# A change to a kernel

A Trainium2 kernel in Tile. Each change is traced through the code before it is run; then its result is given, and at the end why.

## The inputs

From the reference program:

~~~python
D_MODEL = 1024
BATCH = 1
SEQ = 1024
DEPTH = 1
N_HEADS = 16
HEAD_DIM = D_MODEL // N_HEADS
D_ATTN = N_HEADS * HEAD_DIM
BLOCK_Q = 128
SB_SCALE = HEAD_DIM ** -0.5
POOL_WINDOWS = (2, 4, 8, 16)
N_POOL_GROUPS = len(POOL_WINDOWS)
D_POOL = D_MODEL
POOL_GROUP_DIM = D_POOL // N_POOL_GROUPS
SPLITS = (D_ATTN, D_ATTN, D_ATTN, D_ATTN, D_POOL, D_POOL, D_MODEL, D_MODEL)
IN_COLS = sum(SPLITS)
EPS = 1e-6
kernel_name = "hybrid_stickbreak_pool_block"
_drawn_inputs = setup_inputs
def setup_inputs(seed: int = 0) -> dict:
    key = jax.random.key(seed)
    ks = jax.random.split(key, 13)
    f32 = jnp.float32
    nrm = lambda k, shape, s: jax.random.normal(k, shape, f32) * s
    return {
        "x": nrm(ks[0], (BATCH, SEQ, D_MODEL), 1.0),
        "c": nrm(ks[1], (BATCH, D_MODEL), 1.0),
        "norm_gain": 1.0 + nrm(ks[2], (DEPTH, D_MODEL), 0.05),
        "w_ada": nrm(ks[3], (DEPTH, D_MODEL, 3 * D_MODEL), 0.5 * D_MODEL ** -0.5),
        "b_ada": nrm(ks[4], (DEPTH, 3 * D_MODEL), 0.01),
        "w_in": nrm(ks[5], (DEPTH, D_MODEL, IN_COLS), D_MODEL ** -0.5),
        "pool_w": nrm(ks[6], (DEPTH, N_POOL_GROUPS, POOL_GROUP_DIM, POOL_GROUP_DIM), POOL_GROUP_DIM ** -0.5),
        "pool_scale": 1.0 + nrm(ks[7], (DEPTH, D_POOL), 0.1),
        "w_branch_a": nrm(ks[8], (DEPTH, D_ATTN, D_MODEL), D_ATTN ** -0.5),
        "w_branch_b": nrm(ks[9], (DEPTH, D_POOL, D_MODEL), D_POOL ** -0.5),
        "w_out": nrm(ks[10], (DEPTH, D_MODEL, D_MODEL), D_MODEL ** -0.5),
        "final_gain": 1.0 + nrm(ks[11], (D_MODEL,), 0.05),
    }
def setup_inputs(seed=0):
    import zlib
    import numpy as np
    out = dict(_drawn_inputs(seed))
    spreads = {}
    factors = {'norm_gain': 5.294, 'b_ada': 8.0, 'pool_scale': 5.329}
    for name, (base, spread) in spreads.items():
        noise = np.random.default_rng([zlib.crc32(name.encode()), seed]).standard_normal(out[name].shape)
        drawn = base * np.exp(spread * noise) if base else spread * noise
        out[name] = __import__('jax').numpy.asarray(drawn.astype(out[name].dtype))
    for name, factor in factors.items():
        out[name] = (out[name] * factor).astype(out[name].dtype)
    return out
~~~

## The kernel

This version passes the check below.

~~~python
from contextlib import ExitStack
from itertools import cycle
import concourse.bass as bass
import concourse.tile as tile
from concourse import mybir
from concourse._compat import with_exitstack
from concourse.masks import make_identity
F32 = mybir.dt.float32
F32R = mybir.dt.float32r
AF = mybir.ActivationFunctionType
ALU = mybir.AluOpType
PSUM = bass.MemoryType.PSUM
P = 128
D = 1024
S = 1024
KB = D // P
NP = 8
QUANTA = (70,) * 8
GATES = (0, 1, 2, 1, 2, 1, 1, 2)
HT_ORDER = ((0, 0), (0, 2), (1, 0), (1, 2), (0, 1), (0, 3), (1, 1), (1, 3))
LEAD = {0: 3, 1: 3, 2: 3, 3: 3}
NBE = (4, 4)
SHARE = (7,) * 8
DEPTH = 2
FIRST = (32, 30)
Z_TAGS = ("z",)
BANKS = {"pj": 2, "z": 2, "av": 2, "tr": 2}
NWT = 4
PLAIN = 8
LO_V = (1, 1, 1, 1, 1, 1, 1, 0)
LO_PB = (1, 1, 1, 1, 1, 1, 2, 2)
DIFFS = {1: 0, 4: 1, 7: 2, 10: 3}
HD = 64
LOAD_WO = (0, 0, 0, 1, 1, 2, 2, 2)
WHOLE, G2 = 2, 1
BUSY = 10
EPS = 1e-6
WINDOWS = (2, 4, 8, 16)
CQ, CK, CV, CZA, CU, CZB, CMA, CMB = (8 * i for i in range(8))
@with_exitstack
def block_kernel(ctx, tc, a, out):
    nc = tc.nc
    v, act, gp = nc.vector, nc.scalar, nc.gpsimd
    def pool(name, **kw):
        return tc.tile_pool(name=name, bufs=1, reuse_waits="tile", **kw)
    const = ctx.enter_context(pool("const"))
    big = ctx.enter_context(pool("big"))
    wts = ctx.enter_context(pool("wts"))
    dram = ctx.enter_context(tc.tile_pool(name="dram", bufs=1, space=bass.MemoryType.DRAM))
    psp = ctx.enter_context(tc.tile_pool(name="psp", bufs=2, space=PSUM))
    def bank(tag, name):
        return psp.tile([P, 512], F32, tag=tag, bufs=BANKS[tag], name=name)
    ga_d = dram.tile([NP, P, S], F32, name="ga_d")
    sa_d = dram.tile([KB, P, S], F32, name="sa_d")
    g_d = dram.tile([1, D], F32, name="g_d")
    v_d = dram.tile([NP, P, 8, 4 * HD], F32, name="v_d")
    sb_d = dram.tile([KB, P, S], F32, name="sb_d")
    pb_d = dram.tile([KB, P, S], F32, name="pb_d")
    u_d = dram.tile([KB, P, S], F32, name="u_d")
    wl_d = dram.tile([5 * KB, P, D], F32, name="wl_d")
    ident = const.tile([P, P], F32, name="ident")
    make_identity(nc, ident)
    ones = const.tile([P, P], F32, name="ones")
    gp.memset(ones, 1.0)
    mhalf = const.tile([P, 8], F32, name="mhalf")
    gp.memset(mhalf, -0.5)
    vecs = const.tile([P, 40], F32, name="vecs")
    nc.sync.dma_start(vecs, a["vecs"])
    c_v, gain_v, psc_v = vecs[:, 0:8], vecs[:, 8:16], vecs[:, 16:24]
    bada_v = vecs[:, 24:40]
    pinned = [False]
    def order(op):
        def issue(*args, **kw):
            ins = op(*args, **kw)
            if pinned[0]:
                tc.keep_in_program_order(ins)
        return issue
    mm = order(nc.tensor.matmul)
    def transpose(dst, src):
        order(nc.tensor.transpose)(dst, src, ident)
    def split(src, shape, pl, tag, bufs, hi_eng, lo_eng, name):
        hl = pl.tile([shape[0], 2] + list(shape[1:]), F32R, tag=tag, bufs=bufs, name=name)
        hi, lo = hl[:, 0], hl[:, 1]
        copy_to(hi_eng, hi, src)
        lo_eng.tensor_tensor(lo, src, hi.bitcast(F32), op=ALU.subtract)
        return hi, lo
    def copy_to(eng, dst, src):
        if eng is act:
            act.copy(dst, src)
        elif eng is gp:
            gp.tensor_scalar(dst, src, 1.0, 0.0, op0=ALU.mult, op1=ALU.add)
        else:
            v.tensor_copy(dst, src)
    def load_w(src, name, hi_eng, lo_eng):
        raw = wts.tile([P, KB, P], F32, tag="raw", bufs=2, name=name + "_raw")
        nc.sync.dma_start(raw.rearrange("p k c -> p (k c)"), src)
        return split(raw, [P, KB, P], wts, "whl", 2, hi_eng, lo_eng, name)
    tiles = []
    gates = [c + j for j in range(KB) for c in (CMA, CMB)]
    for p in range(NP):
        tiles += [CK + p, CQ + p] + [gates.pop(0) for _ in range(GATES[p])] + [CZA + p]
    tiles += gates
    early_lo = iter(range(PLAIN, len(tiles)))
    def make_lo(pl, n, tag=None):
        for _ in range(n):
            i = next(early_lo)
            if tag:
                raw, hi = (pl.tile([P, D], t_, tag=tag, bufs=5, name=f"l{i}_{n_}") for n_, t_ in (("raw", F32), ("hi", F32R)))
            else:
                raw = pl.tile([P, D], F32, tag="lraw", bufs=3, name=f"l{i}_raw")
                hi = pl.tile([P, D], F32R, tag="lhi", bufs=1, name=f"l{i}_hi")
            nc.sync.dma_start(raw, a["w_in"][tiles[i]])
            act.copy(hi, raw)
            v.tensor_sub(raw.bitcast(F32R), raw, hi.bitcast(F32))
            nc.sync.dma_start(wl_d[i], raw)
    def load_parts(i, name):
        if i < PLAIN:
            return load_w(a["w_in"][tiles[i]], name, act, gp)
        raw = wts.tile([P, KB, P], F32, tag="raw", bufs=2, name=name + "_raw")
        nc.sync.dma_start(raw.rearrange("p k c -> p (k c)"), a["w_in"][tiles[i]])
        hl = wts.tile([P, 2, KB, P], F32R, tag="whl", bufs=2, name=name)
        nc.sync.dma_start(hl[:, 1].rearrange("p k c -> p (k c)").bitcast(F32), wl_d[i])
        act.copy(hl[:, 0], raw)
        return hl[:, 0], hl[:, 1]
    def mm3(ps, whl, mhl, kbs, mov, first=True, last=True):
        (wh, wl), (mh, ml) = whl, mhl
        n = len(kbs)
        for i, kb in enumerate(kbs):
            for j, (w, m) in enumerate(((wh, mh), (wh, ml), (wl, mh))):
                mm(
                    ps, w[:, kb], mov(m, kb),
                    start=first and i == 0 and j == 0, stop=last and i == n - 1 and j == 2,
                )
    hT = big.tile([P, 2, KB, S], F32R, tag="hm", bufs=1, name="hT")
    h_hi, h_lo = hT[:, 0], hT[:, 1]
    def hmov(sh):
        return lambda m, kb: m[:, kb, sh * 512:sh * 512 + 512]
    def project(ct, name, use, he, le):
        whl = load_w(a["w_in"][ct], name, he, le)
        for sh in range(2):
            ps = bank("pj", f"{name}_{sh}")
            mm3(ps, whl, (h_hi, h_lo), range(KB), hmov(sh))
            use(sh, ps)
    def sigmoid_out(pl, bufs, dst, name):
        def use(sh, ps):
            sg = pl.tile([P, 512], F32, tag="sg", bufs=bufs, name=f"{name}_sg{sh}")
            tc.keep_in_program_order(act.activation(sg, ps, AF.Sigmoid))
            act.dma_start(dst[:, sh * 512:sh * 512 + 512], sg)
        return use
    def copy_out(pl, bufs, dst, name):
        def use(sh, ps):
            sg = pl.tile([P, 512], F32, tag="sg", bufs=bufs, name=f"{name}_sg{sh}")
            act.copy(sg, ps)
            act.dma_start(dst[:, sh * 512:sh * 512 + 512], sg)
        return use
    early = ExitStack()
    first = early.enter_context(pool("first", side="right"))
    with pool("init") as init:
        sig = const.tile([P, 8], F32, name="csig")
        act.activation(sig, c_v, AF.Sigmoid)
        sc = const.tile([P, 8], F32, name="csilu")
        v.tensor_mul(sc, c_v, sig)
        affb = const.tile([P, 8], F32, name="affb")
        v.scalar_tensor_tensor(affb, bada_v[:, 8:16], 1.0, gain_v, ALU.add, ALU.mult)
        crow = init.tile([P, D], F32, tag="vjunk", bufs=1, name="crow")[0:1]
        nc.sync.dma_start(crow, a["c_row"])
        scb = init.tile([P, D], F32, name="scb")
        idle = bank("av", "idle")
        for _ in range(BUSY):
            mm(idle[:, :P], ones, ident, start=True, stop=True)
        def spread():
            crows = [bank("tr", f"crow{hf}") for hf in range(2)]
            for hf in range(2):
                mm(crows[hf], ones[0:1, :], crow[:, hf * 512:hf * 512 + 512], start=True, stop=True)
            for hf in range(2):
                sigb = init.tile([P, 512], F32, tag="hf", bufs=2, name=f"sigb{hf}")
                order(act.activation)(sigb, crows[hf], AF.Sigmoid)
                order(v.tensor_mul)(scb[:, hf * 512:hf * 512 + 512], crows[hf], sigb)
        mods = init.tile([P, KB, 2], F32, name="mods")
        mod = [mods[:, kb] for kb in range(KB)]
        xe = [init.tile([P, D + 1], F32, name=f"x{sb}") for sb in range(4)]
        for x_ in xe:
            gp.memset(x_[:, D:], (EPS * D) ** 0.5)
        xs = [x_[:, :D] for x_ in xe]
        def load(dst, src):
            tc.keep_in_program_order(nc.sync.dma_start(dst, src))
        def load_x(sb):
            if sb in (4, 6):
                pr = init.tile([P, 2, D], F32, tag="wa", bufs=3, name=f"x{sb}")
                xs.extend([pr[:, 0], pr[:, 1]])
            load(xs[sb], a["x"][sb * P:(sb + 1) * P, :])
        stats = {}
        def square_x(sb):
            st = stats[sb] = init.tile([P, 4], F32, tag="st", bufs=4, name=f"st{sb}")
            junk = init.tile([P, D + 1], F32, tag="junk", bufs=1, name=f"junk{sb}")[:, :D + (sb < 4)]
            order(act.activation)(junk, xs[sb] if sb > 3 else xe[sb], AF.Square, scale=D ** -0.5, accum_out=st[:, 0:1])
            if sb > 3:
                gp.tensor_scalar(st[:, 0:1], st[:, 0:1], 1.0, EPS, op0=ALU.mult, op1=ALU.add)
            gp.tensor_tensor(st[:, 2:3], st[:, 0:1], mhalf[:, 0:1], op=ALU.pow)
        def scale_x(sb, cl=slice(0, D)):
            order(v.tensor_scalar_mul)(xs[sb][:, cl], xs[sb][:, cl], stats[sb][:, 2:3])
        was = {}
        def load_mod(kb, parts=(slice(0, 2),)):
            if kb not in was:
                was[kb] = init.tile([P, 2, D], F32, tag="wa", bufs=3, name=f"wa{kb}")
            for i in parts:
                load(was[kb][:, i].rearrange("p k c -> p (k c)"), a["w_mod"][kb][:, i.start * D:i.stop * D])
        accs_m = {}
        def modulation(kb, parts_=(0, 1)):
            wa = was[kb]
            if kb not in accs_m:
                accs_m[kb] = init.tile([P, 2], F32, tag="acc", bufs=2, name=f"acc{kb}")
            acc = accs_m[kb]
            for i in parts_:
                vj = init.tile([P, D], F32, tag="vjunk", bufs=1, name=f"mj{kb}_{i}")
                order(v.scalar_tensor_tensor)(vj, wa[:, i], 1.0, scb, ALU.mult, ALU.mult, accum_out=acc[:, i:i + 1])
                if kb == 0 and i == 0:
                    order(v.tensor_add)(mod[0][:, 0:1], acc[:, 0:1], bada_v[:, 0:1])
                elif kb == 0:
                    order(v.scalar_tensor_tensor)(mod[0][:, 1:2], acc[:, 1:2], gain_v[:, 0:1], affb[:, 0:1], ALU.mult, ALU.add)
                elif i == 0:
                    order(act.activation)(mod[kb][:, 0:1], acc[:, 0:1], AF.Identity, bias=bada_v[:, kb:kb + 1])
                else:
                    order(act.activation)(mod[kb][:, 1:2], acc[:, 1:2], AF.Identity, bias=affb[:, kb:kb + 1], scale=gain_v[:, kb:kb + 1])
            if parts_[-1] == 1:
                del was[kb]
        xts = {}
        def turn_x(sh, kb):
            pt = xts[sh, kb] = bank(("tr", "av")[kb % 2], f"xt{sh}_{kb}")
            for i in range(4):
                transpose(pt[:, i * P:(i + 1) * P], xs[4 * sh + i][:, kb * P:(kb + 1) * P])
        def make_h(sh, kb, lo_eng):
            hf = init.tile([P, 512], F32, tag="hf", bufs=2, name=f"hf{sh}_{kb}")
            order(act.activation)(hf, xts.pop((sh, kb)), AF.Identity, bias=mod[kb][:, 0:1], scale=mod[kb][:, 1:2])
            sl = slice(sh * 512, sh * 512 + 512)
            order(act.copy)(h_hi[:, kb, sl], hf)
            lows[kb] = hf
            if lo_eng:
                low_h(sh, kb, lo_eng)
        lows = {}
        def low_h(sh, kb, lo_eng):
            hf, sl = lows.pop(kb), slice(sh * 512, sh * 512 + 512)
            order(lo_eng.tensor_sub)(h_lo[:, kb, sl], hf, h_hi[:, kb, sl].bitcast(F32))
        NA = 6
        tags = ("pj", "pj", "z", "z", "av", "tr")
        wg, maps, halves = {}, {}, {}
        def load_map(g):
            maps[g] = init.tile([P, 2, 256], F32, tag="praw", bufs=2, name=f"praw{g}")
            load(maps[g], a["pool_w"][g].rearrange("(k p) d -> p k d", p=P))
        def load_half(g, hf, raw=None):
            if raw is None:
                raw = wts.tile([P, D], F32, tag="raw", bufs=2, name=f"wt{g}_{hf}_raw")
            load(raw, a["w_ut"][g, hf])
            halves[g, hf] = raw.rearrange("p (c k) -> p c k", c=2)
        def split_map(g):
            hl = init.tile([P, 2, 2, 256], F32R, tag="phl", bufs=1, name=f"phl{g}")
            order(act.copy)(hl[:, 0], maps[g])
            order(v.tensor_sub)(hl[:, 1], maps[g], hl[:, 0].bitcast(F32))
            maps[g] = hl
        def split_half(g, hf):
            raw = halves[g, hf]
            hl = halves[g, hf] = wts.tile([P, 2, 2, 512], F32R, tag="whl", bufs=2, name=f"wt{g}_{hf}")
            order(act.copy)(hl[:, 0], raw)
            order(v.tensor_sub)(hl[:, 1], raw, hl[:, 0].bitcast(F32))
        def mapped(g, q, tag):
            if g not in wg:
                wg[g] = first.tile([P, 2, KB, 256], F32R, tag="wg", bufs=4, name=f"wg{g}")
            ps = bank(tag, f"wm{g}_{q}")
            th, ml = halves[g, q // 2], maps[g]
            for e in range(2):
                ks = slice((2 * q + e) % 4 * P, (2 * q + e) % 4 * P + P)
                pairs = [(th[:, cb, ks], ml[:, cb]) for cb in range(2)] if g < WHOLE else [
                    (th[:, i, cb, ks], ml[:, j, cb]) for i, j in ((0, 0), (0, 1), (1, 0)) for cb in range(2)]
                for n, (l, r) in enumerate(pairs):
                    mm(ps[:, e * 256:e * 256 + 256], l, r, start=n == 0, stop=n == len(pairs) - 1)
            def out(which=(0, 1)):
                dst = wg[g][:, :, 2 * q:2 * q + 2].rearrange("p i k d -> p i (k d)")
                if 0 in which:
                    order(act.copy)(dst[:, 0], ps)
                if 1 in which:
                    order(v.tensor_sub)(dst[:, 1], ps, dst[:, 0].bitcast(F32))
            return out
        def parts(i):
            sl = slice(i % 2 * P, i % 2 * P + P)
            return wg[i // 2][:, 0, :, sl], wg[i // 2][:, 1, :, sl]
        use = [copy_out(first, 2, u_d[i], f"u{i}") for i in range(KB)]
        load_half(0, 0)
        load_map(0)
        load_half(0, 1)
        load_x(0)
        load_map(1)
        t1 = wts.tile([P, 2, KB * P], F32, tag="whl", bufs=2, name="wt1")
        load_half(1, 0, t1[:, 0])
        load_x(1)
        load_mod(0, [slice(0, 1)])
        load_x(2)
        load_mod(0, [slice(1, 2)])
        load_x(3)
        load_half(1, 1, t1[:, 1])
        load_mod(1)
        load_mod(2)
        pinned[0] = True
        hi, lo_ = (0,), (1,)
        m00 = mapped(0, 0, "pj")
        square_x(0)
        m00(hi)
        m00(lo_)
        m01 = mapped(0, 1, "pj")
        m01(hi)
        spread()
        scale_x(0)
        m01(lo_)
        m02 = mapped(0, 2, "z")
        square_x(1)
        m02()
        scale_x(1)
        m03 = mapped(0, 3, "z")
        modulation(0, (0,))
        m03()
        square_x(2)
        m10 = mapped(1, 0, "pj")
        m10(hi)
        m11 = mapped(1, 1, "pj")
        modulation(0, (1,))
        load_mod(3)
        load_map(2)
        for hf in range(2):
            load_half(2, hf)
        square_x(3)
        scale_x(2, slice(0, P))
        m10(lo_)
        m11(hi)
        scale_x(3, slice(0, P))
        m11(lo_)
        turn_x(0, 0)
        m12 = mapped(1, 2, "av")
        scale_x(2, slice(P, D))
        scale_x(3, slice(P, D))
        make_h(0, 0, None)
        m13 = mapped(1, 3, "tr")
        turn_x(0, 1)
        m12(hi)
        modulation(1)
        load_mod(4)
        low_h(0, 0, v)
        m13(hi)
        m12(lo_)
        make_h(0, 1, None)
        m13(lo_)
        whl = {i: parts(i) for i in range(4)}
        accs = [bank(tags[i], f"ua{i}") for i in range(4)]
        h = (h_hi, h_lo)
        sl = slice(0, 512)
        def cast(g, hf):
            raw = halves[g, hf]
            hl = halves[g, hf] = wts.tile([P, 2, 2, 512], F32R, tag="whl", bufs=2, name=f"wt{g}_{hf}")
            order(act.copy)(hl[:, 0], raw)
            return lambda: order(v.tensor_sub)(hl[:, 1], raw, hl[:, 0].bitcast(F32))
        def cast_map(g):
            raw = maps[g]
            hl = maps[g] = init.tile([P, 2, 2, 256], F32R, tag="phl", bufs=1, name=f"phl{g}")
            order(act.copy)(hl[:, 0], raw)
            return lambda: order(v.tensor_sub)(hl[:, 1], raw, hl[:, 0].bitcast(F32))
        def modulate(kb):
            modulation(kb)
            if kb + 3 < KB:
                load_mod(kb + 3)
        pend = {}
        for kb in range(KB):
            new = kb == 4
            if new:
                for i in (4, 5):
                    whl[i] = parts(i)
                    accs.append(bank(tags[i], f"ua{i}"))
            todo = [(i, k) for i in range(len(accs)) for k in range(0 if i > 3 and new else kb, kb + 1)]
            for n, (i, k) in enumerate(todo):
                mm(accs[i], whl[i][0][:, k], h_hi[:, k, sl], start=k == 0, stop=False)
                mm(accs[i], whl[i][1][:, k], h_hi[:, k, sl], start=False, stop=False)
            if kb + 2 < KB:
                turn_x(0, kb + 2)
            if kb == 2:
                pend["map"]()
                pend["a"]()
                low_h(0, 3, v)
                pend["b"] = cast(2, 1)
                m20, m21 = (mapped(2, q, ("av", "tr")[q]) for q in (0, 1))
                m20(hi)
                modulate(4)
                pend["b"]()
                m20(lo_)
                m21(hi)
                m21(lo_)
            elif kb + 2 < KB:
                modulate(kb + 2)
            if kb + 1 < KB and kb != 2:
                low_h(0, kb + 1, v)
            for i, k in todo:
                mm(accs[i], whl[i][0][:, k], h_lo[:, k, sl], start=False, stop=k == KB - 1)
            if kb == 1:
                pend["map"] = cast_map(2)
            if kb + 2 < KB:
                make_h(0, kb + 2, None)
            if kb == 1:
                pend["a"] = cast(2, 0)
            if kb == 3:
                m22, m23 = (mapped(2, q, ("av", "tr")[q % 2]) for q in (2, 3))
                m22()
                m23()
                load_map(3)
                for hf in range(2):
                    load_half(3, hf)
            if kb == KB - 2:
                for sb in range(4, 8):
                    load_x(sb)
                split_map(3)
                for hf in range(2):
                    split_half(3, hf)
                for sb in range(4, 8):
                    square_x(sb)
                    scale_x(sb)
        for q in range(4):
            mapped(3, q, ("av", "tr")[q % 2])()
        for i in (6, 7):
            whl[i] = parts(i)
        pinned[0] = False
        for i in range(NA):
            use[i](0, accs[i])
        for i in range(NA, KB):
            ps = bank("pj", f"u{i}_0")
            mm3(ps, whl[i], h, range(KB), hmov(0))
            use[i](0, ps)
        for kb in range(KB):
            turn_x(1, kb)
            make_h(1, kb, v)
    invn = const.tile([P, 16], F32, name="invn")
    for j in range(16):
        gp.memset(invn[:, j:j + 1], 1.0 / (16 - j))
    dhls = {}
    def make_d(j):
        win = WINDOWS[j // 2]
        u = dif.tile([P, S + 16], F32, tag="u", bufs=2, name=f"u{j}")
        v.memset(u[:, S:], 0.0)
        nc.sync.dma_start(u[:, :S], u_d[j])
        cur, n, step = u, S + 16, 1
        while step < win:
            nxt = dif.tile([P, S + 16], F32, tag="win", bufs=2, name=f"win{j}_{step}")
            n -= step
            v.tensor_add(nxt[:, :n], cur[:, :n], cur[:, step:step + n])
            cur, step = nxt, 2 * step
        t0 = S - win + 1
        d = dif.tile([P, S], F32, tag="d", bufs=5, name=f"d{j}")
        v.scalar_tensor_tensor(d[:, :t0], cur[:, :t0], 1.0 / win, u[:, :t0], ALU.mult, ALU.subtract)
        tl = dif.tile([P, 16], F32, tag="tl", bufs=2, name=f"tl{j}")
        v.tensor_mul(tl[:, :win - 1], cur[:, t0:S], invn[:, 16 - win + 1:])
        v.tensor_sub(d[:, t0:], tl[:, :win - 1], u[:, t0:S])
        dhls[j] = d
    with pool("vp") as vp:
        def load_wv(hf, k2):
            raw = wts.tile([P, 2, 512], F32, tag="raw", bufs=2, name=f"wv{hf}_{k2}_raw")
            nc.sync.dma_start(raw.rearrange("p k c -> p (k c)"), a["w_v"][hf, k2])
            return split(raw, [P, 2, 512], vp, "wv", 6, act, v, f"wv{hf}_{k2}")
        wv = [[load_wv(0, k2) for k2 in range(4)]]
        for i in reversed(range(KB)):
            ps = bank("pj", f"u{i}_1")
            mm3(ps, whl[i], h, range(KB), hmov(1))
            use[i](1, ps)
            make_lo(vp, 1)
        early.close()
        diffs = ExitStack()
        dif = diffs.enter_context(pool("dif", side="right"))
        for hf in range(2):
            if hf == 0:
                wv.append([load_wv(1, k2) for k2 in range(4)])
            for sb in range(8):
                ss = slice(sb * P, (sb + 1) * P)
                ps = bank("pj", f"v{sb}_{hf}")
                for kb in range(KB):
                    hh, hl = h_hi[:, kb, ss], h_lo[:, kb, ss]
                    wh, wl = (w[:, kb % 2] for w in wv[hf][kb // 2])
                    for n, (l, w) in enumerate(((hh, wh), (hh, wl), (hl, wh))):
                        mm(ps, l, w, start=kb == 0 and n == 0, stop=kb == KB - 1 and n == 2)
                vo = dif.tile([P, 8, 2, HD], F32R, tag="vo", bufs=3, name=f"vo{sb}_{hf}")
                pv = ps.rearrange("p (h d) -> p h d", d=HD)
                act.copy(vo[:, :, 0], pv)
                v.tensor_sub(vo[:, :, 1], pv, vo[:, :, 0].bitcast(F32))
                nc.sync.dma_start(
                    v_d[4 * hf:4 * hf + 4, :, sb].rearrange("n p c -> p n c"),
                    vo.rearrange("p (n h) i d -> p n (h i d)", h=2).bitcast(F32),
                )
                make_lo(vp, LO_V[sb])
                if 8 * hf + sb in DIFFS:
                    make_d(DIFFS[8 * hf + sb])
    with pool("pb") as pb:
        gb = pb.tile([P, 2, KB, S], F32R, name="gb")
        for j in range(KB):
            if j not in dhls:
                make_d(j)
            zs = [pb.tile([P, 512], F32, tag="zs", bufs=3, name=f"zs{j}_{sh}") for sh in range(2)]
            def silu(sh, ps):
                z, sl = zs[sh], slice(sh * 512, sh * 512 + 512)
                act.activation(z, ps, AF.Sigmoid)
                v.tensor_mul(z, ps, z)
                v.scalar_tensor_tensor(z, dhls[j][:, sl], psc_v[:, j:j + 1], z, ALU.mult, ALU.mult)
                act.copy(gb[:, 0, j, sl], z)
                v.tensor_sub(gb[:, 1, j, sl], z, gb[:, 0, j, sl].bitcast(F32))
            project(CZB + j, f"wzb{j}", silu, act, v)
            del dhls[j]
        gacc, bg = (dif.tile([P, S + 16], F32, tag="u", bufs=2, name=n)[:, :D] for n in ("gacc", "bg"))
        nc.sync.dma_start(bg, a["b_gate"].broadcast_to([P, D]))
        for j in range(KB):
            sm = [pb.tile([P, 512], F32, tag="zs", bufs=3, name=f"sm{j}_{sh}") for sh in range(2)]
            whl = load_w(a["w_branch_b"][j], f"wb{j}", v, gp)
            wg = wts.tile([P, D], F32, tag="raw", bufs=2, name=f"wg{j}")
            nc.sync.dma_start(wg, a["w_gate"][j * P:(j + 1) * P, :])
            if j == 0:
                v.tensor_scalar_mul(gacc, wg, sc[:, 0:1])
            else:
                v.scalar_tensor_tensor(gacc, wg, sc[:, j:j + 1], gacc, ALU.mult, ALU.add)
            for sh in range(2):
                ps = bank("pj", f"pb{j}_{sh}")
                mm3(ps, whl, (gb[:, 0], gb[:, 1]), range(KB), hmov(sh))
                act.copy(sm[sh], ps)
                nc.sync.dma_start(pb_d[j][:, sh * 512:sh * 512 + 512], sm[sh])
            make_lo(dif, LO_PB[j], "d")
        for hf in range(2):
            sl = slice(hf * 512, hf * 512 + 512)
            ps = bank("z", f"gate{hf}")
            mm(ps, ones, gacc[:, sl], start=True, stop=True)
            v.tensor_add(bg[:, sl], ps, bg[:, sl])
        nc.sync.dma_start(g_d, bg[0:1, :])
    diffs.close()
    logits = ExitStack()
    atz = logits.enter_context(pool("atz", side="right"))
    with pool("at") as at:
        pair = {}
        klz = [atz.tile([P, 2, S], F32R, name=f"kl{i}") for i in range(2)]
        for t_ in klz:
            for h in range(2):
                gp.memset(t_[64 * (1 - h):64 * (1 - h) + 64, h].bitcast(F32), 0.0)
        def pair_tiles(p, use):
            def tile_(tag, shape, dt=F32R, pl=atz):
                return pl.tile([P] + shape, dt, tag=tag, bufs=2, name=f"{tag}_{p}")
            if use is use_k:
                pair[p] = dict(kh=tile_("kh", [2, S]), kl=klz[p % 2])
            elif use is use_q:
                pair[p]["q"] = [tile_(f"q{h}", [S]) for h in range(2)]
            elif use is use_za:
                pair[p].update(vv=tile_("vv", [8, 2, 2, HD], pl=at), za=tile_("za", [S], F32, at))
        def half(h):
            return slice(64 * h, 64 * h + 64)
        def use_q(p, sh, ps):
            qs, sl = pair[p]["q"], slice(sh * 512, sh * 512 + 512)
            for h in range(2):
                r, o = half(h), half(1 - h)
                act.copy(qs[h][r, sl], ps[r])
                v.tensor_sub(qs[h][o, sl], ps[r], qs[h][r, sl].bitcast(F32))
        def use_k(p, sh, ps):
            kh, kl, sl = pair[p]["kh"], pair[p]["kl"], slice(sh * 512, sh * 512 + 512)
            for h in range(2):
                r, o = half(h), half(1 - h)
                act.copy(kh[r, h, sl], ps[r])
                v.tensor_sub(kl[r, h, sl], ps[r], kh[r, h, sl].bitcast(F32))
                act.dma_start(kh[o, h, sl].bitcast(F32), kh[r, h, sl].bitcast(F32))
        def load_v(p):
            nc.sync.dma_start(pair[p]["vv"].rearrange("p b h i d -> p (b h i d)").bitcast(F32), v_d[p].rearrange("p b c -> p (b c)"))
        def use_za(p, sh, ps):
            z = pair[p]["za"][:, sh * 512:sh * 512 + 512]
            act.activation(z, ps, AF.Sigmoid)
            v.tensor_mul(z, ps, z)
        def projections():
            todo = []
            gates = [(c + j, j, d_) for j in range(KB) for c, d_ in ((CMA, sa_d), (CMB, sb_d))]
            for p in range(NP):
                todo += [(CK + p, p, use_k), (CQ + p, p, use_q)]
                todo += [gates.pop(0) for _ in range(GATES[p])]
                todo.append((CZA + p, p, use_za))
            todo += gates
            ws = {}
            def load(i):
                if i < len(todo) and i not in ws:
                    ct = todo[i][0]
                    assert ct == tiles[i]
                    ws[i] = load_parts(i, f"w{ct}_{i}")
            for i, (ct, p, use) in enumerate(todo):
                load(i)
                load(i + 1)
                pair_tiles(p, use)
                if use is use_za:
                    load_v(p)
                gate = use not in (use_k, use_q, use_za)
                if gate:
                    out_ = sigmoid_out(at, 3, use[p], f"m{ct}")
                for sh in range(2):
                    ps = bank("pj", f"p{ct}_{sh}")
                    for kb in range(KB):
                        wh, wl = ws[i]
                        for n, (w, m) in enumerate(((wh, h_hi), (wh, h_lo), (wl, h_hi))):
                            mm(ps, w[:, kb], m[:, kb, sh * 512:sh * 512 + 512], start=kb == 0 and n == 0, stop=kb == KB - 1 and n == 2)
                        if kb < KB - 1:
                            yield (ct, sh, kb)
                    if gate:
                        out_(sh, ps)
                    else:
                        use(p, sh, ps)
                    yield (ct, sh, KB - 1)
                del ws[i]
        def load_ga(sh, ps):
            ga = []
            for p in ps:
                r_ = fing.tile([P, 512], F32, tag="gr", bufs=3, name=f"gr{sh}_{p}")
                ins = (act if sh == 0 else nc.sync).dma_start(r_, ga_d[p][:, sh * 512:sh * 512 + 512])
                if sh == 1:
                    tc.keep_in_program_order(ins)
                g_ = fing.tile([P, 2, 512], F32R, tag="ga", bufs=12, name=f"ga{sh}_{p}")
                act.copy(g_[:, 0], r_)
                v.tensor_sub(g_[:, 1], r_, g_[:, 0].bitcast(F32))
                ga.append(g_)
            return ga
        unit_rows = {}
        z_tags = cycle(Z_TAGS)
        def z_items(u):
            p, h, t = u
            st = pair[p]
            rows = unit_rows[u] = []
            for qb in (2 * t, 2 * t + 1):
                n0 = qb * P
                W = S - n0
                om = atz.tile([P, S], F32, tag="om", bufs=2, name=f"om{p}_{h}_{qb}")
                g = t // 2
                be = at.tile([P, S - 512 * g], F32, tag=f"be{g}", bufs=NBE[g], name=f"be{p}_{h}_{qb}")
                nch = (W + 511) // 512
                b0 = 0
                for i in range(nch):
                    n = -(-((W - b0) // P) // (nch - i)) * P
                    zp = bank(next(z_tags), f"z{p}_{h}_{qb}_{i}")
                    ks, qsl = slice(n0 + b0, n0 + b0 + n), slice(n0, n0 + P)
                    mm(zp[:, :n], st["q"][h][:, qsl], st["kh"][:, h, ks], start=True, stop=False)
                    mm(zp[:, :n], st["q"][h][:, qsl], st["kl"][:, h, ks], start=False, stop=True)
                    act.activation(om[:, b0:b0 + n], zp[:, :n], AF.Sigmoid, scale=-0.125)
                    act.activation(be[:, b0:b0 + n], zp[:, :n], AF.Sigmoid, scale=0.125)
                    b0 += n
                    if i == 0:
                        for tl, fill in ((om, 1.0), (be, 0.0)):
                            gp.affine_select(out=tl[:, :P], in_=tl[:, :P], pattern=[[1, P]], compare_op=ALU.is_gt, fill=fill, base=0, channel_multiplier=-1)
                    if i == nch - 1:
                        v.tensor_tensor_scan(om[:, :W], om[:, :W], om[:, :W], 1.0, ALU.mult, ALU.min)
                        v.tensor_mul(be[:, 1:W], be[:, 1:W], om[:, :W - 1])
                        rows.append(be)
                    yield
        def turn(u, kp):
            p, h, t = u
            rows, k0 = unit_rows[u], 2 * t
            pt = bank("tr", f"wt{p}_{h}_{t}_{kp}")
            blocks, off = [], 0
            for kb in (2 * kp, 2 * kp + 1):
                qn = min(2, kb - k0 + 1)
                for i in range(qn):
                    col = (kb - k0 - i) * P
                    transpose(pt[:, off + i * P:off + (i + 1) * P], rows[i][:, col:col + P])
                blocks.append((kb, off, qn * P))
                off += qn * P
            wt = at.tile([P, 2, 512], F32R, tag="wt", bufs=NWT, name=f"wt{p}_{h}_{t}_{kp}")
            act.copy(wt[:, 0, :off], pt[:, :off])
            v.tensor_sub(wt[:, 1, :off], pt[:, :off], wt[:, 0, :off].bitcast(F32))
            return wt, blocks if kp > t else blocks[::-1]
        def product(u, kp, wt, blocks):
            p, h, t = u
            vv = pair[p]["vv"]
            if kp == t:
                avs[u] = bank("av", f"av{p}_{h}_{t}").rearrange("p (a q) -> p a q", a=2)
            for j, (kb, o, n) in enumerate(blocks):
                mm(
                    avs[u][:, :, :n], vv[:, kb, h].rearrange("p a d -> p (a d)"), wt[:, :, o:o + n],
                    start=kp == t and j == 0, stop=kp == 3 and j == 1,
                )
        def finish(u):
            p, h, t = u
            del unit_rows[u]
            av, r = avs.pop(u), half(h)
            if h == 0:
                both[t] = at.tile([P, 256], F32, tag="tp", bufs=3, name=f"tp{p}_{t}")
            tp = both[t]
            act.copy(tp[r], av[64:128, 0])
            for i in range(2):
                v.tensor_add(tp[r], av[0:64, i], tp[r])
            if h == 1:
                sl = slice(t * 256, t * 256 + 256)
                gp.tensor_mul(tp, tp, pair[p]["za"][:, sl])
                nc.sync.dma_start(ga_d[p][:, sl], tp)
            if (h, t) == HT_ORDER[-1]:
                del pair[p]
        avs = {}
        both = {}
        units = [(p, h, t) for p in range(NP) for h, t in HT_ORDER]
        ahead = {}
        for i, u in enumerate(units):
            ahead.setdefault(i - LEAD[u[2]], []).append(u)
        proj = projections()
        def fill(n):
            for _ in range(n):
                if next(proj, None) is None:
                    return
        def n_z(u):
            return 4 if u[2] < 2 else 2
        chunks = [(u, kp) for u in units for kp in range(u[2], 4)]
        turned_ = []
        def turn_next():
            c = len(turned_)
            if c < len(chunks):
                turned_.append(turn(*chunks[c]))
        def av_items(u):
            c = chunks.index((u, u[2]))
            for kp in range(u[2], 4):
                turn_next()
                yield
                product(u, kp, *turned_[c])
                turned_[c] = None
                c += 1
                if kp == 3:
                    finish(u)
                yield
        def first_items():
            for _ in range(DEPTH):
                turn_next()
                yield
        def step(zus, i, quanta):
            gens = [(z_items(zu), n_z(zu)) for zu in zus]
            if i == -1:
                gens.append((first_items(), DEPTH))
            if i >= 0:
                gens.append((av_items(units[i]), 2 * (4 - units[i][2])))
            order = sorted(((k + 0.5) / n, j) for j, (g, n) in enumerate(gens) for k in range(n))
            done = 0
            for k, (_, j) in enumerate(order):
                next(gens[j][0])
                upto = quanta * (k + 1) // len(order)
                fill(upto - done)
                done = upto
            for g, _ in gens:
                assert next(g, None) is None
        fill(FIRST[0])
        pinned[0] = True
        early_ = sorted(s_ for s_ in ahead if s_ < 0)
        for n, s_ in enumerate(early_):
            step(ahead[s_], s_, FIRST[1] * (n + 1) // len(early_) - FIRST[1] * n // len(early_))
        for p in range(NP):
            used = 0
            for k in range(8):
                upto = QUANTA[p] * sum(SHARE[:k + 1]) // sum(SHARE)
                step(ahead.get(p * 8 + k, []), p * 8 + k, upto - used)
                used = upto
                if p * 8 + k == max(ahead):
                    logits.close()
                    fing = ctx.enter_context(pool("fing", side="right"))
                    ga = load_ga(0, range(NP - 1))
        pinned[0] = False
        ga += load_ga(0, [NP - 1])
        fill(10000)
    with pool("fin") as fin:
        def load_wo(kb):
            wr = fin.tile([P, D], F32, tag="wor", bufs=2, name=f"wor{kb}")
            nc.sync.dma_start(wr, a["w_out"][kb * P:(kb + 1) * P, :])
            tc.keep_in_program_order(act.copy(wo[:, 0, kb], wr))
            v.tensor_sub(wo[:, 1, kb], wr, wo[:, 0, kb].bitcast(F32))
        bg = fin.tile([P, D], F32, name="bg")
        nc.sync.dma_start(bg, g_d.broadcast_to([P, D]))
        fg = fin.tile([P, D], F32, name="fg")
        nc.sync.dma_start(fg, a["final_gain"].broadcast_to([P, D]))
        wo = big.tile([P, 2, KB, D], F32R, tag="hm", bufs=1, name="wo")
        wo_blocks = iter(range(KB))
        for sh in range(2):
            sl = slice(sh * 512, sh * 512 + 512)
            ms = []
            for j in range(KB):
                whl = load_w(a["w_branch_a"][j], f"wa{sh}_{j}", act, v)
                s_ = fin.tile([P, 512], F32, tag="s_", bufs=2, name=f"s{sh}_{j}")
                nc.sync.dma_start(s_, sa_d[j][:, sl])
                m_ = fin.tile([P, 512], F32, tag="m_", bufs=2, name=f"m{sh}_{j}")
                nc.sync.dma_start(m_, sb_d[j][:, sl])
                b_ = fin.tile([P, 512], F32, tag="b_", bufs=2, name=f"b{sh}_{j}")
                nc.sync.dma_start(b_, pb_d[j][:, sl])
                v.tensor_mul(m_, m_, b_)
                ps = bank("pj", f"pa{sh}_{j}")
                n = 0
                for p in range(NP):
                    for w, m in ((whl[0], ga[p][:, 0]), (whl[0], ga[p][:, 1]), (whl[1], ga[p][:, 0])):
                        mm(ps, w[:, p], m, start=n == 0, stop=n == 23)
                        n += 1
                v.tensor_mul(s_, ps, s_)
                v.tensor_add(m_, m_, s_)
                ms.append(split(m_, [P, 512], fin, "mhl", 8, v, v, f"mhl{sh}_{j}"))
                if sh == 0:
                    for _ in range(LOAD_WO[j]):
                        load_wo(next(wo_blocks))
            if sh == 0:
                ga = load_ga(1, range(NP))
            for i in range(4):
                sb = 4 * sh + i
                ss = slice(i * P, (i + 1) * P)
                y = fin.tile([P, D], F32, tag="y", bufs=2, name=f"y{sb}")
                nc.sync.dma_start(y, a["x"][sb * P:(sb + 1) * P, :])
                q = fin.tile([P, 8], F32, tag="qq", bufs=2, name=f"qq{sb}")
                edges = (0, 512, 896, 1024) if sb == 7 else (0, 512, 1024)
                pieces = [slice(b0, b1) for b0, b1 in zip(edges, edges[1:])]
                for c_, cl in enumerate(pieces):
                    w_ = cl.stop - cl.start
                    ps = bank(("z", "tr")[c_ % 2], f"o{sb}_{c_}")[:, :w_]
                    n = 0
                    for kb in range(KB):
                        mh, ml = ms[kb][0][:, ss], ms[kb][1][:, ss]
                        for l, w in ((mh, wo[:, 0, kb, cl]), (mh, wo[:, 1, kb, cl]), (ml, wo[:, 0, kb, cl])):
                            mm(ps, l, w, start=n == 0, stop=n == 23)
                            n += 1
                    t_ = fin.tile([P, 512], F32, tag="t_", bufs=2, name=f"t{sb}_{c_}")[:, :w_]
                    v.tensor_mul(t_, ps, bg[:, cl])
                    v.tensor_add(y[:, cl], y[:, cl], t_)
                    if sb == 7 and c_ > 0:
                        v.scalar_tensor_tensor(t_, y[:, cl], 1.0, y[:, cl], ALU.mult, ALU.mult, accum_out=q[:, c_:c_ + 1])
                    else:
                        act.activation(t_, y[:, cl], AF.Square, accum_out=q[:, c_:c_ + 1])
                    if c_ == 0:
                        gp.tensor_scalar(q[:, 3:4], q[:, 0:1], 1.0 / D, EPS, op0=ALU.mult, op1=ALU.add)
                    else:
                        v.scalar_tensor_tensor(q[:, 3 + c_:4 + c_], q[:, c_:c_ + 1], 1.0 / D, q[:, 2 + c_:3 + c_], ALU.mult, ALU.add)
                    if sb == 7:
                        (gp if c_ == 0 else v).tensor_mul(y[:, cl], y[:, cl], fg[:, cl])
                gp.tensor_tensor(q[:, 7:8], q[:, 2 + len(pieces):3 + len(pieces)], mhalf[:, 0:1], op=ALU.pow)
                for hf in range(2):
                    cl = slice(hf * 512, hf * 512 + 512)
                    o_ = out[sb * P:(sb + 1) * P, cl]
                    if sb < 7:
                        v.scalar_tensor_tensor(y[:, cl], y[:, cl], q[:, 7:8], fg[:, cl], ALU.mult, ALU.mult)
                        nc.sync.dma_start(o_, y[:, cl])
                    elif hf == 0:
                        act.mul(y[:, cl], y[:, cl], q[:, 7:8])
                        act.dma_start(o_, y[:, cl])
                    else:
                        v.tensor_scalar_mul(y[:, cl], y[:, cl], q[:, 7:8])
                        nc.sync.dma_start(o_, y[:, cl])
def kernel(x, c, norm_gain, w_ada, b_ada, w_in, pool_w, pool_scale,
           w_branch_a, w_branch_b, w_out, final_gain):
    import numpy as np
    import concourse.bacc as bacc
    from concourse.bass_utils import run_bass_kernel_spmd
    def cols(t):
        return np.asarray(t).reshape(-1, P).T
    def col_tiles(w):
        w = np.asarray(w)
        k, n = w.shape
        t = w.reshape(k // P, P, n // P, P).transpose(2, 1, 0, 3)
        return np.ascontiguousarray(t).reshape(n // P, P, k)
    b = np.asarray(b_ada)[0]
    wm = np.asarray(w_ada)[0]
    w_mod = wm[:, :2 * D].reshape(D, 2, KB, P).transpose(2, 3, 1, 0)
    b_mod = cols(b[:2 * D])
    w_v = np.asarray(w_in)[0][:, 2 * D:3 * D].reshape(4, 2, P, 2, 512).transpose(3, 0, 2, 1, 4)
    w_ut = np.asarray(w_in)[0][:, CU * P:CU * P + D].reshape(2, 512, 4, 2, P).transpose(2, 0, 4, 3, 1)
    arrays = {
        "x": np.ascontiguousarray(np.asarray(x)[0, ::-1]),
        "vecs": np.ascontiguousarray(np.concatenate(
            [cols(np.asarray(c)[0]), cols(np.asarray(norm_gain)[0]), cols(np.asarray(pool_scale)[0]), b_mod], axis=1)),
        "c_row": np.ascontiguousarray(np.asarray(c)[0][None]),
        "b_gate": np.ascontiguousarray(b[2 * D:][None]),
        "final_gain": np.ascontiguousarray(np.asarray(final_gain)[None]),
        "w_mod": np.ascontiguousarray(w_mod).reshape(KB, P, 2 * D),
        "w_gate": np.ascontiguousarray(wm[:, 2 * D:]),
        "w_in": col_tiles(np.asarray(w_in)[0]),
        "w_ut": np.ascontiguousarray(w_ut).reshape(4, 2, P, D),
        "w_v": np.ascontiguousarray(w_v).reshape(2, 4, P, D),
        "pool_w": np.ascontiguousarray(np.asarray(pool_w)[0]),
        "w_branch_a": col_tiles(np.asarray(w_branch_a)[0]),
        "w_branch_b": col_tiles(np.asarray(w_branch_b)[0]),
        "w_out": np.ascontiguousarray(np.asarray(w_out)[0]),
    }
    nc = bacc.Bacc("TRN2", target_bir_lowering=False, num_devices=1, dynamic_dma_scratch_size=2048)
    aps = {k: nc.dram_tensor(f"in_{k}", t.shape, F32, kind="ExternalInput").ap() for k, t in arrays.items()}
    out = nc.dram_tensor("out_y", (S, D), F32, kind="ExternalOutput").ap()
    with tile.TileContext(nc, schedule_with_timeline_sim=True) as tc:
        block_kernel(tc, aps, out)
    r = run_bass_kernel_spmd(nc, [{f"in_{k}": t for k, t in arrays.items()}], core_ids=[0])
    y = np.asarray(r.results[0]["out_y"])
    return np.ascontiguousarray(y[::-1])[None]
~~~

## The check

Each version is built for the chip and then run in the instruction-level simulator with its race detector on. The run must end, and the outputs must be finite and agree with the reference within bounds. A version can fail by a data race, a semaphore race, a deadlock, NaN or inf, wrong values, a read of memory that it has not written, or a refusal by the build. The simulator fills memory that was never written with NaN and refuses most reads of bytes that still belong to an earlier tile. Tile gives a tile its slot at its first write; tiles of one tag take their slots in the order in which the code first writes them, while other ready work may be reordered; a deadlock over slots is found when the kernel is built.

## Change 1, to the kernel above

~~~diff
--- before.py
+++ after.py
@@ -357,58 +357,76 @@
             order(act.copy)(hl[:, 0], raw)
             return lambda: order(v.tensor_sub)(hl[:, 1], raw, hl[:, 0].bitcast(F32))
         def cast_map(g):
-            raw = maps[g]
-            hl = maps[g] = init.tile([P, 2, 2, 256], F32R, tag="phl", bufs=1, name=f"phl{g}")
-            order(act.copy)(hl[:, 0], raw)
-            return lambda: order(v.tensor_sub)(hl[:, 1], raw, hl[:, 0].bitcast(F32))
-        def modulate(kb):
-            modulation(kb)
-            if kb + 3 < KB:
-                load_mod(kb + 3)
-        pend = {}
+            raws[g] = maps[g]
+            maps[g] = init.tile([P, 2, 2, 256], F32R, tag="phl", bufs=1, name=f"phl{g}")
+            order(act.copy)(maps[g][:, 0], raws[g])
+        def low_map(g):
+            order(v.tensor_sub)(maps[g][:, 1], raws.pop(g), maps[g][:, 0].bitcast(F32))
+        raws = {}
+        def hi_products(todo):
+            for i, k in todo:
+                mm(accs[i], whl[i][0][:, k], h_hi[:, k, sl], start=k == 0, stop=False)
+                mm(accs[i], whl[i][1][:, k], h_hi[:, k, sl], start=False, stop=False)
+        def lo_products(todo):
+            for i, k in todo:
+                mm(accs[i], whl[i][0][:, k], h_lo[:, k, sl], start=False, stop=k == KB - 1)
         for kb in range(KB):
-            new = kb == 4
-            if new:
+            todo = [(i, kb) for i in range(len(accs))]
+            hi_products(todo)
+            if kb == 4:
+                m22 = mapped(2, 2, "av")
+                m22()
                 for i in (4, 5):
                     whl[i] = parts(i)
                     accs.append(bank(tags[i], f"ua{i}"))
-            todo = [(i, k) for i in range(len(accs)) for k in range(0 if i > 3 and new else kb, kb + 1)]
-            for n, (i, k) in enumerate(todo):
-                mm(accs[i], whl[i][0][:, k], h_hi[:, k, sl], start=k == 0, stop=False)
-                mm(accs[i], whl[i][1][:, k], h_hi[:, k, sl], start=False, stop=False)
+                late = [(i, k) for i in (4, 5) for k in range(5)]
+                hi_products(late)
+                todo += late
             if kb + 2 < KB:
                 turn_x(0, kb + 2)
-            if kb == 2:
-                pend["map"]()
-                pend["a"]()
+            if kb == 0:
+                modulation(2, (0,))
+                cast_map(2)
+                modulation(2, (1,))
+                low_h(0, 1, v)
+            elif kb == 1:
+                modulation(3, (0,))
+                t2a_lo = cast(2, 0)
+                modulation(3, (1,))
+                low_h(0, 2, v)
+            elif kb == 2:
+                low_map(2)
+                t2a_lo()
+                t2b_lo = cast(2, 1)
+                modulation(4)
                 low_h(0, 3, v)
-                pend["b"] = cast(2, 1)
-                m20, m21 = (mapped(2, q, ("av", "tr")[q]) for q in (0, 1))
-                m20(hi)
-                modulate(4)
-                pend["b"]()
-                m20(lo_)
-                m21(hi)
-                m21(lo_)
+                t2b_lo()
+            elif kb == 3:
+                m20 = mapped(2, 0, "av")
+                modulation(5, (0,))
+                m20()
+                modulation(5, (1,))
             elif kb + 2 < KB:
-                modulate(kb + 2)
-            if kb + 1 < KB and kb != 2:
+                modulation(kb + 2)
+            if kb + 5 < KB:
+                load_mod(kb + 5)
+            if 3 < kb and kb + 1 < KB:
                 low_h(0, kb + 1, v)
-            for i, k in todo:
-                mm(accs[i], whl[i][0][:, k], h_lo[:, k, sl], start=False, stop=k == KB - 1)
-            if kb == 1:
-                pend["map"] = cast_map(2)
-            if kb + 2 < KB:
-                make_h(0, kb + 2, None)
-            if kb == 1:
-                pend["a"] = cast(2, 0)
+            if kb == 4:
+                m23 = mapped(2, 3, "av")
+                m23(hi)
+            lo_products(todo)
             if kb == 3:
-                m22, m23 = (mapped(2, q, ("av", "tr")[q % 2]) for q in (2, 3))
-                m22()
-                m23()
+                m21 = mapped(2, 1, "tr")
+                m21()
+                low_h(0, 4, v)
                 load_map(3)
                 for hf in range(2):
                     load_half(3, hf)
+            if kb + 2 < KB:
+                make_h(0, kb + 2, None)
+            if kb == 4:
+                m23(lo_)
             if kb == KB - 2:
                 for sb in range(4, 8):
                     load_x(sb)
~~~

### Trace

1. The diff, in order.
 - `cast_map` keeps its act copy but stores the source in `raws[g]`. A new `low_map(g)` does the subtract. It touches tags `praw` (2) and `phl` (1).
 - `modulate` and `pend` go away. `load_mod` becomes one call under `kb + 5 < KB`, tag `wa` (3).
 - `hi_products` and `lo_products` wrap the matmuls into `accs[i]`.
 - At kb 4, accumulators 4 and 5 (banks `av`, `tr`) now open after `hi_products(todo)` and after `m22`. Their catch-up list is `late`.
 - `modulation` is split into parts, and the casts of half-weights (2,0) and (2,1) move, tag `whl` (2).
 - `mapped(2, q)` moves: q0 and q1 to kb 3, q2 and q3 to kb 4. The banks are `av`, `tr`, `av`, `av`.
 - `low_h(0, 4)` moves to kb 3 after `lo_products`. `make_h(0, kb + 2)` stays near the trip's end, tag `hf` (2).

2. Names. `raws = {}` is bound before the first `cast_map(2)`. `hi_products` closes over `accs`, `whl`, `h_hi` and `sl`. `sl` is `slice(0, 512)` here, and `block_kernel` rebinds it only in later blocks, after every call. `hi` and `lo_` are still `(0,)` and `(1,)`. Nothing printed later uses `pend`, `modulate` or `new`. No Python error arises.

3. Is every modulation done, and before its use? kb 0 does 2, kb 1 does 3, kb 2 does 4, kb 3 does 5 (in two parts). The branch `elif kb + 2 < KB` gives 6 at kb 4 and 7 at kb 5. `modulation(2, (0,))` leaves `was[2]` in place, because `parts_[-1]` is 0; the second call reads the same tile and `accs_m[2]`, then deletes. `make_h(0, kb + 2)` comes later in the same trip each time, so `mod[kb+2]` has both columns.

4. Do the `wa` slots allow the loads? Loads 0 to 4 precede the loop. The loop adds 5, 6, 7 at kb 0, 1, 2, right after modulations 2, 3, 4. When wa5 is first written, wa3 and wa4 are live and wa2 is finished: three slots. wa6 and wa7 go the same way. x4 and x6 take `wa` slots at kb 6, after modulation 7. No load in the pinned sync order waits for a later reader.

5. Is `h_lo` written before it is read?
 - Column 0 comes before the loop. Columns 1, 2, 3 come at kb 0, 1, 2.
 - At kb 3 neither the chain nor `if 3 < kb` calls `low_h`. `lo_products` there reads only k=3, already written. Then `low_h(0, 4, v)` runs.
 - At kb 4, `low_h(0, 5)` runs, and `lo_products` reads k=4 plus k 0 to 4 for the late pair, all written.
 - kb 5 writes 6 and kb 6 writes 7. kb 7 adds none and needs none.
 Every `lows.pop` has its `make_h`. With `hf` at two slots, `low_h(0, 4)` precedes `make_h(0, 5)`, so at most one earlier `hf` is live when another is written.

6. `h_hi`: `make_h(0, k)` runs in trip k-2, before `hi_products` of trip k. For `late`, k=4 was written at kb 2.

7. Is `wg[2]` complete where the late pair reads it? `mapped(2, q)` writes blocks 2q and 2q+1.
 - Blocks 0 to 3 come from `m20()` and `m21()` at kb 3; both call `out` with both halves.
 - Blocks 4 and 5 come from `m22()` at kb 4, before `hi_products(late)`, which reads k 0 to 4.
 - Blocks 6 and 7 come from `m23(hi)` and `m23(lo_)` at kb 4. The first read of block 6 is at kb 6.
 Suspicion: does `lo_products(todo)` at kb 4 read block 6 between the two `m23` outputs? It reads `whl[i][0]` at k ≤ 4 only, so this closes. `wg[2]` exists when `parts(4)` indexes it, since `m20` created it.

8. The operands of `mapped(2, q)`. For g=2 both high and low parts are read. The map's high part is cast at kb 0 and its low part at kb 2 by `low_map(2)`, which pops the raw tile. Half (2,0) is cast at kb 1, with `t2a_lo()` at kb 2. Half (2,1) is cast and completed at kb 2. The first product is at kb 3. The lambda in `cast` binds its own `raw` and `hl`, so rebinding `halves` does no harm.

9. Slots for those operands.
 - `whl`: wt1, wt2_0, wt2_1. wt1 was last read by `m13`'s matmuls, before the loop, so wt2_1 finds a slot at kb 2.
 - wt3_0 and wt3_1 at kb 6 follow the reads of wt2_0 (`m21`) and wt2_1 (`m23`).
 - `raw`: `load_half(3, hf)` at kb 3 follows both subtracts of kb 2.
 - `praw3` at kb 3 may take praw1's slot (last read by `m13`) or praw2's (last read by `low_map`).
 - `phl3` at kb 6 follows `m23`'s matmuls.

10. PSUM `av`, two slots. xt0_3 goes at `make_h(0, 3)` in kb 1. At kb 3 xt0_5 and wm2_0 hold both; `m20()` frees one and `make_h(0, 5)` the other. At kb 4, wm2_2 takes one and is evacuated by `m22()`, then ua4 takes one for the long term. wm2_3 needs the other while ua4 is live; both wm2_2 and xt0_5 have their last readers earlier, so it gets one. At kb 5, xt0_7 needs wm2_3 finished. `m23(lo_)` stands at the end of kb 4, ahead of `turn_x(0, 7)`, so this does not wait on itself.

11. PSUM `tr`. xt0_2 ends at kb 0 and xt0_4 at kb 2; wm2_1 is evacuated at kb 3. ua5 takes one at kb 4 and xt0_6 the other. `make_h(0, 6)` frees it before the `mapped(3, 1)` bank. The tail's alternation then has one free slot in each tag beside ua4 and ua5, and each `mapped(3, q)` is evacuated at once.

12. Could the pinned orders of different engines form a cycle? Steps 3 to 11 found each producer and each slot's last reader earlier in code order than its consumer. With PE, ACT, DVE and sync loads held to code order, every edge points forward. The split `m23` holds on this test too: PE needs nothing from `m23(lo_)` until kb 5.

13. Accumulation bits. The Trainium skill's PSUM page says a start matmul clears bits over its whole bank and the quadrants written, so two open groups that both start on the same quadrants must not share a bank. ua0 to ua5 each own a bank. A `mapped` bank closes its e=0 group before e=1 starts, and e=0 is never added to again. For ua4 and ua5, `late` begins with k=0, so `start=True` is first for each. k=5, 6, 7 follow, and `stop` comes at the low product of k=7. Each (i, k) gets its three products once: i 0 to 3 for all k, and i 4, 5 for 0 to 4 by `late` then 5 to 7. The sums match.

14. Same-bank access by two engines: `act.copy` and `tensor_sub` of `mapped` are linked through `dst[:, 0]`, and the matmuls of ua4 follow the release of their slot. Tile orders these dependencies. No operand changed type, shape or engine, and no buffer was added.

15. Weighing: no fault was found. The riskiest new access is the late pair reading `wg[2]` while its last quarter is unwritten; `late` stopping at k=4 with `m22()` ahead of it closes that. The next riskiest is bank `av` shared by ua4, wm2_3 and xt0_7, closed by `m23(lo_)` before trip 5. The forecast is a pass.

Verdict before the run: it passes the check (chance of passing: 94 in 100).

### Result

The version passed the check.

## Why change 1 passed

A near version deadlocked:

~~~text
DeadlockException: Deadlock detected!
Tile wv0_0_raw_873 (needed by I-874, InstDMACopy from kernel.py::478) is waiting for a slot of tag 'raw' of pool 'wts' (bufs=2); all of that tag's slots are held by wt3_0_raw_438, wt3_1_raw_440.
Tile wm2_3_503 (needed by I-504, InstMatmult from kernel.py::74) is waiting for a slot of tag 'tr' of pool 'psp' (bufs=2); all of that tag's slots are held by ua5_469, xt0_6_490.
If the tiles on a line above must be live at the same time, raise bufs= for their tag or give some of them another tag.
  line 896, in kernel: with tile.TileContext(nc, schedule_with_timeline_sim=True) as tc:
~~~

From that version to this one:

~~~diff
--- before.py
+++ after.py
@@ -414,5 +414,5 @@
                 low_h(0, kb + 1, v)
             if kb == 4:
-                m23 = mapped(2, 3, "tr")
+                m23 = mapped(2, 3, "av")
                 m23(hi)
             lo_products(todo)
~~~

The easiest break is the bank for `m23` at kb 4. PE, ACT and DVE work is pinned there to code order. `accs.append` has opened ua4 in `av` and ua5 in `tr`, both held to the end of the loop, and `turn_x(0, 6)` has put xt0_6 in the other `tr` slot. Its reader, `make_h(0, kb + 2, None)`, comes after `m23(hi)`.

The line `m23 = mapped(2, 3, "av")` keeps this right. Beside ua4, the other `av` slot is free or about to be: `make_h(0, 5)` read xt0_5 at kb 3, and `m22()` evacuated wm2_2 before ua4. `m23(lo_)` then ends wm2_3 before `turn_x(0, 7)`.

The near version asks for "tr". Its message shows wm2_3 waiting with the slots held by ua5 and xt0_6. The xt0_6 slot needs `make_h(0, 6)` on ACT, which is pinned behind `m23(hi)`, a copy of wm2_3 itself. That is a cycle at build. The line about wv0_0_raw is likely a consequence: the splits that would free wt3_0_raw and wt3_1_raw come later in the stuck order.

The deciding rule comes from the code and the message: a slot's last reader must not be pinned behind the instruction that needs the slot.

On a chip. No chip run of this version is shown, and a pass in the simulator leaves that open.

The trace in hindsight. The forecast was right. Step 10 decided it, with steps 11 and 12: it counted ua4 plus wm2_3 in `av` and placed the last readers of wm2_2 and xt0_5 earlier. Step 11 put ua5 and xt0_6 together in `tr`, exactly the holders the near version's message names, though the trace did not test `tr` as a choice for wm2_3. The pass settles the build-time slot question of steps 4 and 9 to 12, and in the simulator the write-before-read order of steps 5 to 8. No step rested on left-out lines.

To carry over. When a short-lived PSUM tile is moved among long-lived accumulators in pinned code, list the live tiles of its tag at its first write, and check that each needed slot's last reader stands before that write and before any pinned copy of the new tile.
